# A change to a kernel

A Trainium2 kernel in Tile. Each change is traced through the code before it is run; then its result is given, and at the end why.

## The inputs

From the reference program:

~~~python
D_MODEL = 1024
BATCH = 1
SEQ = 256
DEPTH = 2
N_EVEN = (DEPTH + 1) // 2
N_ODD = DEPTH // 2
GROUP_WIDTH = D_MODEL // 2
RET_HEADS = 4
RET_HEAD_DIM = GROUP_WIDTH // RET_HEADS
RET_W = RET_HEADS * RET_HEAD_DIM
RET_THETA = 10000.0
DIFF_HEADS = 4
DIFF_HEAD_DIM = GROUP_WIDTH // (2 * DIFF_HEADS)
DIFF_V_DIM = 2 * DIFF_HEAD_DIM
DIFF_QK_W = 2 * DIFF_HEADS * DIFF_HEAD_DIM
DIFF_V_W = DIFF_HEADS * DIFF_V_DIM
ROPE_THETA = 500000.0
DIFF_ROT_DIM = DIFF_HEAD_DIM // 4
MLA_HEADS = 4
MLA_Q_RANK = 256
MLA_KV_RANK = 128
MLA_NOPE = 64
MLA_ROPE = 32
MLA_V = GROUP_WIDTH // MLA_HEADS
GLA_HEADS = 4
GLA_K_DIM = GROUP_WIDTH // 2 // GLA_HEADS
GLA_V_DIM = GROUP_WIDTH // GLA_HEADS
GLA_K_W = GLA_HEADS * GLA_K_DIM
GLA_V_W = GLA_HEADS * GLA_V_DIM
GLA_GATE_RANK = 16
GLA_TAU = 16.0
CHUNK = 64
Q_BLOCK = 128
N_GROUPS = 4
EXPERTS_PER_GROUP = 8
N_EXPERTS = N_GROUPS * EXPERTS_PER_GROUP
TOP_K_IN_GROUP = 2
D_EXPERT = 512
MOE_BLOCK = 128
ALPHA = (2.0 * DEPTH) ** 0.25
def setup_inputs(seed=0):
    out = dict(first_inputs(seed))
    for name, value in second_inputs(seed + 1).items():
        if name != "x":
            out[name + "_2"] = value
    return out
def setup_inputs(seed=0):
    import zlib
    import numpy as np
    out = dict(_drawn_inputs(seed))
    spreads = {}
    factors = {'ev_lk1': 6.237,
     'ev_lq2': 6.317,
     'ev_lk2': 2.933,
     'ev_subln': 8.0,
     'od_q_norm': 8.0,
     'od_w_uq': 3.669,
     'od_kv_norm': 8.0,
     'od_gla_w2_f': 4.565,
     'od_gla_w2_b': 4.024,
     'od_gla_norm': 8.0,
     'moe_b_grp': 8.0,
     'moe_b_exp': 8.0,
     'pool_scale_2': 8.0,
     'hgrn_norm_g_2': 8.0}
    for name, (base, spread) in spreads.items():
        noise = np.random.default_rng([zlib.crc32(name.encode()), seed]).standard_normal(out[name].shape)
        drawn = base * np.exp(spread * noise) if base else spread * noise
        out[name] = __import__('jax').numpy.asarray(drawn.astype(out[name].dtype))
    for name, factor in factors.items():
        out[name] = (out[name] * factor).astype(out[name].dtype)
    return out
~~~

## The kernel

This version passes the check below. Parts that the changes do not touch are left out, as marked.

~~~python
import math
from contextlib import ExitStack, contextmanager
import numpy as np
import concourse.bass as bass
import concourse.tile as tile
from concourse import mybir
F32 = mybir.dt.float32
F32R = mybir.dt.float32r
I32 = mybir.dt.int32
U32 = mybir.dt.uint32
AF = mybir.ActivationFunctionType
ALU = mybir.AluOpType
# ... lines 13 to 15 left out
P = 128
# ... lines 17 to 26 left out
QUARTERS = [(0, 0), (0, 1), (1, 0), (1, 1)]
HALVES = [(0, 0), (1, 0), (0, 1), (1, 1)]
class Net:
    def __init__(self, tc, es, A, ring=6):
        self.tc, self.nc, self.A = tc, tc.nc, A
        nc = self.nc
        pool = lambda name, bufs, **k: es.enter_context(tc.tile_pool(name=name, bufs=bufs, **k))
# ... lines 34 to 39 left out
        self.acc = pool("acc", 1, space=PSUM)
# ... lines 41 to 45 left out
        self.turn, self.slots = 0, []
# ... lines 47 to 70 left out
    def phase(self, slots=""):
        with ExitStack() as es:
            pool = lambda name, bufs: es.enter_context(self.tc.tile_pool(name=self.nm(name), bufs=bufs, reuse_waits="tile"))
# ... lines 74 to 81 left out
        self.turn, self.slots = 0, []
    def nm(self, s):
        self.n += 1
        return f"{s}_{self.n}"
    def load(self, src):
        slots = self.slots or [(self.ring, "w")]
# ... lines 88 to 97 left out
        elif tag[0] == "m":
            t = pool.tile([P, 2048], F32, tag=tag, name=self.nm("w"), bufs=1)
        else:
            t = pool.tile([P, KC, T], F32R, tag=tag, name=self.nm("w"), bufs=3)
# ... lines 102 to 117 left out
    def exp_ln(self, t):
        nc = self.nc
        a = nc.scalar.activation(t, t, AF.Exp, scale=-1.0)
        self.tc.add_manual_dep(a.ins, self.tables.ins.name, NO_SYNC, reason="tables")
        nc.scalar.activation(t, t, AF.Ln, bias=1.0)
    def split(self, src, n=2048, late=False):
# ... lines 124 to 126 left out
        def part(eng, a, b):
            c = slice(a, b)
            r.append(eng.tensor_tensor(lo[:, c], src[:, c], hi[:, c].bitcast(F32), ALU.subtract))
# ... lines 130 to 170 left out
    def new_xT(self):
        self.x2 = self.sb.tile([P, KC, 2, T], F32R, tag="x2", name=self.nm("x2"), bufs=1)
# ... lines 173 to 179 left out
    def put_T(self, src, blk, k0, xT):
# ... lines 181 to 185 left out
        self.fence(nc.scalar.copy(dh, pt), nc.vector.tensor_tensor(dl, pt, dh.bitcast(F32), ALU.subtract))
# ... lines 187 to 191 left out
    def load_offset(self, i):
# ... lines 193 to 196 left out
        self.nc.gpsimd.tensor_tensor(two[32:40], raw[32:40], two[32:40].bitcast(F32), ALU.subtract)
    def turned(self, out, src, j):
        self.nc.tensor.matmul(out, src, self.ident, is_transpose=True, start=j == 0, stop=False, skip_group_check=True)
    def residual(self, acc, xf, pieces=QUARTERS):
# ... lines 201 to 203 left out
    def keep_busy(self, bank, n, any=None):
        bank = bank.rearrange("p a b -> p (a b)") if len(bank.shape) == 3 else bank
        for _ in range(n):
            self.nc.tensor.matmul(bank, self.zero, self.any if any is None else any, start=True, stop=True)
    def new_xf(self):
        return self.sb.tile([P, 4, P], F32, tag="xf", name=self.nm("xf"), bufs=4)
    def norm(self, acc, ln, parts, out=None, plan=None, order=QUARTERS, first=None, idle=0):
        nc, sm = self.nc, self.sm
        V, S, G = nc.vector, nc.scalar, nc.gpsimd
# ... lines 213 to 224 left out
        def gained(blk, h):
            V.scalar_tensor_tensor(z[blk][:, h], acc[blk][h], mv[blk][:, 0:1], gain[h], ALU.subtract, ALU.mult)
        def scaled(blk, h):
            S.activation(z[blk][:, h], z[blk][:, h], AF.Copy, scale=rs[blk])
        def last(blk, h):
            V.scalar_tensor_tensor(z[blk][:, h], z[blk][:, h], rs[blk], offset[:, h], ALU.mult, ALU.add)
            (S if h else nc.sync).dma_start(out[blk * P:(blk + 1) * P, h * 512:(h + 1) * 512], z[blk][:, h])
        def busy(blk, h, n):
            pts[blk, h] = self.bank([4, P])
            self.keep_busy(pts[blk, h], n)
        def turn(blk, h):
            if (blk, h) not in pts:
                pts[blk, h] = self.bank([4, P])
            for j in range(4):
                self.turned(pts[blk, h][:, j], z[blk][:, h, j * P:(j + 1) * P], j)
            nc.tensor.matmul(pts[blk, h], offset, self.pick[:, 4 * h:4 * h + 4].unsqueeze(2).to_broadcast([P, 4, P]),
                             start=False, stop=True, skip_group_check=True)
        def whole(blk, h, eng=S):
            xf[blk][h] = self.new_xf()
            return eng.copy(xf[blk][h], pts[blk, h]) if eng is S else V.tensor_copy(xf[blk][h], pts[blk, h])
        def hi(blk, h):
            S.copy(xT[0][:, 4 * h:4 * h + 4, blk * P:(blk + 1) * P], pts[blk, h])
        def lo(blk, h):
            dh, dl = (x[:, 4 * h:4 * h + 4, blk * P:(blk + 1) * P] for x in xT)
            return V.tensor_tensor(dl, pts[blk, h], dh.bitcast(F32), ALU.subtract)
# ... lines 250 to 321 left out
    def ffn(self, pre, ln_i, out=None):
        with self.phase():
# ... lines 324 to 336 left out
            def do_down(c, hh, hl, pieces):
# ... lines 338 to 340 left out
                for blk, h in pieces:
                    s = slice((c % 2) * D + h * 512, (c % 2) * D + h * 512 + 512)
                    bs = slice(blk * P, (blk + 1) * P)
                    self.mm3(acc[blk][h], (hh[:, bs], hl[:, bs]), (dh[:, s], dl[:, s]), False, c == NFC - 1, skip_group_check=True)
# ... lines 345 to 347 left out
            def summed(h, bank):
                nc.vector.tensor_reduce(h, bank.rearrange("p i t -> p t i"), AX.X, ALU.add)
            def parted(h):
                hh = self.pb.tile([P, T], F32R, tag="hh", name=self.nm("hh"), bufs=KEPT)
                hl = self.pb.tile([P, T], F32R, tag="hl", name=self.nm("hl"), bufs=KEPT)
                two = nc.scalar.copy(hh, h), nc.vector.tensor_tensor(hl, h, hh.bitcast(F32), ALU.subtract)
# ... lines 354 to 359 left out
            for blk in range(2):
                bs = slice(blk * P, (blk + 1) * P)
# ... lines 362 to 364 left out
            for c in range(1, NFC):
# ... lines 366 to 369 left out
                for g, t in enumerate((sl, h)):
                    ps = self.ps.tile([P, 2, T], F32, tag="ps", name=self.nm("gu"))
                    for k in range(KC):
                        s = slice((g * KC + k) * P, (g * KC + k + 1) * P)
                        nc.tensor.matmul(ps, wh[:, s], x2[:, k], start=k == 0, stop=False, skip_group_check=True)
                        nc.tensor.matmul(ps[:, 0], wl[:, s], xh[:, k], start=False, stop=k == KC - 1, skip_group_check=True)
# ... lines 376 to 378 left out
                    if c == 1 and g == 0:
                        pt = self.bank([T])
# ... lines 381 to 402 left out
    def router_weights(self, wr, br):
        nc = self.nc
        w = self.ep.tile([P, KC * 40], F32, tag="wr", name=self.nm("wr"), bufs=1)
        nc.sync.dma_start(w, wr)
        bb = self.ep.tile([P, 40], F32, tag="br", name=self.nm("br"), bufs=1)
        nc.sync.dma_start(bb, br.to_broadcast([P, 40]))
        return w, bb
    def router(self, w):
# ... lines 411 to 413 left out
        L, M, R, G = tile([40], "L"), tile([32], "M", F32R), tile([32], "R"), tile([32], "G")
        cnt = sm.tile([1, 32], F32, tag="r_cnt", name=self.nm("cnt"))
        b = {}
        def logits(xf, blk, h):
            if blk == h == 0:
                bank = self.acc.tile([P, 512], F32, tag="a00", name=self.nm("pl"))
                b["pl"] = bank[:, 0:80].rearrange("p (b e) -> p b e", b=2)
                b["pr"] = bank[:, 80:176].rearrange("p (b e) -> p b e", b=3)
# ... lines 422 to 430 left out
        def choose():
            nc.vector.tensor_tensor(L, b["pl"], bb.unsqueeze(1).to_broadcast([P, 2, 40]), ALU.add)
            b["gm"], gi = top(L[:, :, 0:8], "g")
            V = tile([32], "V")
# ... lines 435 to 455 left out
        def odds():
            gm, em = b["gm"], b["em"]
            d, ge = b["d"], b["ge"] = tile([1], "d"), tile([4], "ge")
            nc.vector.tensor_tensor(ge, L[:, :, 0:4], gm[:, :, 0:1].to_broadcast([P, 2, 4]), ALU.subtract)
            nc.vector.tensor_tensor(d, em[:, :, 1:2], em[:, :, 0:1], ALU.subtract)
            nc.scalar.activation(ge, ge, AF.Exp)
            nc.scalar.activation(d, d, AF.Exp)
        def gates():
            d, ge, oh = b["d"], b["ge"], b["oh"]
            gs, s1, w1 = tile([1], "gs"), tile([1], "s1"), tile([1], "w1")
            nc.vector.tensor_reduce(gs, ge, AX.X, ALU.add)
            nc.vector.tensor_scalar(s1, d, 1.0, ALPHA, ALU.add, ALU.mult)
            nc.vector.tensor_tensor(s1, s1, gs, ALU.mult)
# ... lines 469 to 474 left out
        def more():
            nb = sm.tile([1, 33], F32, tag="r_nb", name=self.nm("nb"))
            nc.vector.tensor_scalar(nb[:, 0:32], cnt, 64.5, None, ALU.is_gt)
            for c in (128.5, 192.5):
                nc.vector.scalar_tensor_tensor(nb[:, 0:32], cnt, c, nb[:, 0:32], ALU.is_gt, ALU.add)
            nc.vector.tensor_reduce(nb[:, 32:33], nb[:, 0:32], AX.X, ALU.add)
            nbi = sm.tile([1, 33], I32, tag="r_nbi", name=self.nm("nbi"))
            nc.vector.tensor_copy(nbi, nb)
            return nbi
        return logits, choose, rank, ranked, count, odds, gates, more
    def turn_x(self, xf, blk, h):
        pt = self.bank([512])
        for j in range(4):
            self.nc.tensor.transpose(pt[:, j * P:(j + 1) * P], xf[blk][h][:, j], self.ident)
        return pt.rearrange("p (q k) -> p k q", k=KC)
    def gather_mm(self, pg, S, xr, q, start, stop):
        per = pg.shape[1]
        for j in range(per):
            for i, v in enumerate(xr):
                for b in range(2):
                    self.nc.tensor.matmul(pg[:, j], v[:, b, q * per + j], S[:, b], start=start and j + i + b == 0,
                                          stop=stop and i == len(xr) - 1 and b == 1, skip_group_check=True)
    def gather_out(self, pg, xg, q):
        per = pg.shape[1]
        dst = xg[:, q * per:(q + 1) * per]
        if q % 2:
            self.nc.vector.tensor_copy(dst, pg)
        else:
            self.nc.scalar.copy(dst, pg)
    def gather(self, S, n, xr, xg, q, s=0):
        pg = self.bank([512 // n, n])
        self.gather_mm(pg, S, xr, q, True, True)
        self.gather_out(pg[:, :, s:], xg[:, :, s:], q)
    def slot_map(self, S, gcol, h=None):
        nc = self.nc
        n = gcol.shape[-1]
        pt = self.ps.tile([P, 2 * P + n], F32, tag="ps", name=self.nm("pst"))
        for b in range(2):
            nc.tensor.transpose(pt[:, b * P:(b + 1) * P], S[:, b], self.ident)
        for b in range(2):
            nc.tensor.matmul(pt[:, 2 * P:2 * P + n], S[:, b], gcol[:, b], start=b == 0, stop=b == 1)
        maps = []
        for i in range(n):
            ST = self.pb.tile([P, 2, P], F32R, tag="ST", name=self.nm("ST"), bufs=3)
            gs = self.pb.tile([P, 1], F32, tag="gs", name=self.nm("gs"), bufs=3)
            for o in range(n):
                src, dst = (slice(64 * k, 64 * k + 64) if n == 2 else slice(0, P) for k in (i, o))
                for c in (nc.vector.tensor_copy(ST[dst], pt[src, 0:2 * P].rearrange("p (b t) -> p b t", b=2)),
                          nc.vector.tensor_copy(gs[dst], pt[src, 2 * P + i:2 * P + i + 1])):
                    if h is not None:
                        self.tc.add_manual_dep(c.ins, h.ins.name, NO_SYNC, reason="h first")
            maps.append((ST, gs))
        return maps
    def expert_in(self, pu, i, xg, ws):
        for half, w in enumerate(ws):
            for k in range(4):
                for j in range(2):
                    self.nc.tensor.matmul(pu[64 * j:64 * j + 64, i], xg[:, 4 * half + k], w[k][:, 256 * j:256 * j + 256],
                                          start=half + k == 0, stop=half == 1 and k == 3)
    def expert_act(self, pu):
# ... lines 535 to 541 stand in the diff
        ph = self.ps.tile([P, 2, P], F32, tag="ps", name=self.nm("ph"))
        for c in range(2):
            nc.tensor.transpose(ph[:, c], h.rearrange("p (f c) -> p c f", c=2)[:, c], self.ident)
# ... lines 545 to 551 stand in the diff
            for c in range(2):
# ... lines 553 to 563 stand in the diff
            y = self.pb.tile([P, 512], F32R, tag=f"y{jj}", name=self.nm("y"), bufs=1)
            nc.scalar.activation(y[r], py[r], AF.Copy, scale=gs[r])
            nc.vector.scalar_tensor_tensor(y[o], py[r], gs[r], y[r].bitcast(F32), ALU.mult, ALU.subtract)
            ys.append(y)
        return ys
    def combine(self, acc, ST, ys, which=QUARTERS):
# ... lines 570 to 579 stand in the diff
        n = len(tiles)
        for i, t in enumerate(tiles):
            m = 4 // n
            v = src.rearrange("p k (j f) -> p (k j) f", f=512)[:, m * i:m * i + m]
            self.nc.sync.dma_start(t.rearrange("p (q f) -> p q f", f=512), v)
        return [t[:, 512 * q:512 * q + 512] for t in tiles for q in range(4 // n)]
    def expert_stream(self, wg, wu, wd):
        vg = wg.rearrange("e (p k) f -> e p k f", p=P)
        vu = wu.rearrange("e (p k) f -> e p k f", p=P)
        vd = wd.rearrange("e (j p c) n -> e j p c n", j=2, p=P)
        return vg, vu, vd, [src for e in range(wg.shape[0]) for src in
                            (vg[e, :, 0:4], vg[e, :, 4:8], vu[e, :, 0:4], vu[e, :, 4:8], vd[e, 0], vd[e, 1])]
    def parted_tiles(self, tag):
        if tag == "h":
            return [self.wk.tile([P, 2048], F32R, tag="wh", name=self.nm("w")).bitcast(F32)]
        if tag == "n":
            return [self.sb.tile([P, 2, 512], F32, tag="n", name=self.nm("w")).rearrange("p a b -> p (a b)") for _ in range(2)]
        return [self.new_xf().rearrange("p a b -> p (a b)") for _ in range(4)]
    def load_early(self, tiles, router, *w):
        if not self.early:
            self.routes = self.router_weights(*router)
        for c in tiles:
            t = [self.shared_tile()] if c == "e" else self.x_halves()
            for t in t:
                self.early.append(self.load_tiles(self.expert_stream(*w)[3][1 + len(self.early)], [t]))
    def share_tile(self, n):
        self.lasting = ExitStack()
        self.ep = self.lasting.enter_context(self.tc.tile_pool(name=self.nm("ep"), bufs=n, reuse_waits="tile"))
    def free_tile(self):
        if self.ep:
            self.lasting.close()
            self.ep = None
    def shared_tile(self):
        return self.ep.tile([P, 2048], F32, tag="e", name=self.nm("e"))
    def moe(self, slots, pre, *a):
        with self.phase(slots):
            f = self._moe(pre, *a)
        self.free_tile()
        return f
    def _moe(self, pre, wg, wu, wd, ln_i):
        nc, tc = self.nc, self.tc
        E = wg.shape[0]
        vg, vu, vd, stream = self.expert_stream(wg, wu, wd)
        loaded, self.early = self.early, []
        self.turn = len(loaded)
        first = stream[0]
        del stream[:1 + self.turn]
        def fetch(n):
            for _ in range(min(n, len(stream))):
                if len(stream) <= 6 * (E - 9):
                    self.turn += next(i for i in range(len(self.slots)) if self.slots[(self.turn + i) % len(self.slots)][0])
                pool, tag = self.slots[self.turn % len(self.slots)]
                if pool:
                    loaded.append(self.quarters(self.load(stream.pop(0))))
                else:
                    self.turn += 1
                    loaded.append(self.load_tiles(stream.pop(0), self.parted_tiles(tag)))
        w = self.routes
        fetch(len(self.slots) - 3 - self.turn)
        def one_hot(e0, R):
            S = self.pb.tile([P, 2, 4, 64], F32R, tag="S", name=self.nm("S"))
            for b in range(2):
                nc.vector.tensor_tensor(S[:, b], self.iota1.unsqueeze(1).to_broadcast([P, 4, 64]),
                                        R[:, b, e0:e0 + 4].unsqueeze(2).to_broadcast([P, 4, 64]), ALU.is_equal)
            return S
# ... lines 645 to 647 left out
        flat = lambda S: S.rearrange("p b e s -> p b (e s)")
        logits, choose, rank, ranked, count, odds, gates, more = self.router(w)
        xr = [self.wk.tile([P, 2, KC, P], F32R, tag="wl", name=self.nm("xr")) for _ in range(2)]
        AC, V = nc.scalar, nc.vector
        b0 = {}
        def plan(xf, turn, whole):
# ... lines 654 to 656 left out
                    x0.append(self.sb.tile([P, 2, 512], F32, tag="n", name=self.nm("x0")).rearrange("p a b -> p (a b)").rearrange("p (k f) -> p k f", k=KC))
                AC.copy(half(x0[blk], h), pt[blk, h])
            def hi(blk):
                AC.copy(xr[0][:, blk], x0[blk])
            def lo(blk):
                V.tensor_tensor(xr[1][:, blk], x0[blk], xr[0][:, blk].bitcast(F32), ALU.subtract)
            pt, x0 = {}, []
            for h in range(2):
                whole(0, h)
                logits(xf, 0, h)
                turn(1, h)
            whole(1, 0)
            whole(1, 1, V)
            pt[0, 0] = self.turn_x(xf, 0, 0)
            logits(xf, 1, 0)
            logits(xf, 1, 1)
            raw(0, 0)
            for q in QUARTERS[1:]:
                pt[q] = self.turn_x(xf, *q)
                raw(*q)
            hi(0)
            choose()
            acc = b0["acc"] = self.accs()
            self.residual(acc, xf, QUARTERS[1:3])
            R = b0["R"] = rank()
            odds()
            hi(1)
            ranked()
            S0 = self.pb.tile([P, 2, 64], F32, tag="sl", name=self.nm("S0"), bufs=1)
            V.tensor_tensor(S0, self.iota1.unsqueeze(1).to_broadcast([P, 2, 64]), R[:, :, 0:1].to_broadcast([P, 2, 64]), ALU.is_equal)
            self.residual(acc, xf, QUARTERS[3:])
            count()
            xg = b0["xg"] = xg_tile()
            for g in range(2):
                pg = self.bank([4, 64])
                for k in range(4):
                    for b in range(2):
                        nc.tensor.matmul(pg[:, k], x0[b][:, 4 * g + k], S0[:, b], start=k + b == 0, stop=b == 1, skip_group_check=True)
                (V.tensor_copy if g else AC.copy)(xg[:, 4 * g:4 * g + 4, 0:64], pg)
            self.residual(acc, xf, QUARTERS[:1])
            b0["S"] = one_hot(0, R)
            b0["G"] = gates()
            for blk in range(2):
                lo(blk)
            b0["nbi"] = more()
        def overflow():
            total = nc.values_load(nbi[0:1, 32:33], min_val=0, max_val=96)
            with tc.If(total > 0):
                ov = [self.sb.tile([P, 2, 512], F32, tag="n", name=self.nm("ov")) for _ in range(2)]
                for t in ov:
                    nc.vector.memset(t, 0.0)
                ow = self.wk.tile([P, 2048], F32R, tag="wh", name=self.nm("ow")).bitcast(F32)
                with tc.For_i(0, E, 1) as e:
                    n_e = nc.values_load(nbi[0:1, bass.ds(e, 1)], min_val=0, max_val=3)
                    with tc.For_i(0, n_e, 1) as b:
                        rb = self.pb.tile([P, 2], F32, tag="orb", name=self.nm("orb"))
                        bv = self.pb.tile([P, 1], F32, tag="obv", name=self.nm("obv"))
                        gc = self.pb.tile([P, 2, 1], F32, tag="ogc", name=self.nm("ogc"))
                        nc.vector.tensor_copy(rb, R[:, :, bass.ds(e, 1)])
                        nc.vector.tensor_copy(gc, G[:, :, bass.ds(e, 1)])
# ... lines 717 to 723 stand in the diff
                        self.gather(oS[:, :, 0], 64, xr, ox, 0)
                        (ST, gs), = self.slot_map(flat(oS).bitcast(F32), gc)
                        def again(v, k):
                            for i in range(2):
                                src = v[bass.ds(e, 1), :, 4 * i:4 * i + 4] if k == 4 else v[bass.ds(e, 1), i]
                                nc.scalar.dma_start(ow.rearrange("p (k f) -> p k f", k=k), src.rearrange("o p k f -> (o p) k f"))
                                yield self.quarters(ow)
                        pu = self.bank([2, 256])
                        for i, v in enumerate((vg, vu)):
                            self.expert_in(pu, i, ox, again(v, 4))
                        hT = self.expert_turn(self.expert_act(pu)[0])
                        y = self.expert_down(hT, again(vd, 2), gs)
                        for i in range(2):
                            for j in range(2):
                                po = self.bank([512])
                                nc.tensor.matmul(po, ST[:, i], y[j], start=True, stop=True)
                                nc.vector.tensor_tensor(ov[i][:, j], ov[i][:, j], po, ALU.add)
                for i in range(2):
                    for j in range(2):
                        nc.tensor.matmul(acc[i][j], self.ident, ov[i][:, j], start=False, stop=False, skip_group_check=True)
        pre(plan=plan)
        self.load_offset(ln_i)
        loaded.insert(0, self.load_tiles(first, self.parted_tiles("h")))
        fetch(3)
        acc, R, S, xg, G, nbi = (b0[k] for k in ("acc", "R", "S", "xg", "G", "nbi"))
        nxt, pend = None, None
        for e in range(E):
            fetch(6 - len(loaded))
            ws = [loaded.pop(0) for _ in range(6)]
            if e == E - 1:
                self.slots = []
                self.prepare(True)
                ln = self.load_gain(ln_i)
            i = e % 4
            if i == 0 and nxt:
                S, xg = nxt
            x_e = xg[:, :, 64 * i:64 * i + 64]
            with tc.manual_schedule(engines={PE}):
                pu = self.bank([2, 256])
# ... lines 763 to 769 stand in the diff
                if i == 0:
                    nxt = (one_hot(e + 4, R), xg_tile()) if e + 4 < E else None
                if i % 2 == 0:
                    maps = self.slot_map(flat(S[:, :, i:i + 2]).bitcast(F32), G[:, :, e:e + 2], last)
                ST, gs = maps[i % 2]
                ahead, then = [], []
                if nxt:
                    ahead.append(lambda: self.gather(flat(nxt[0]), 256, xr, nxt[1], i))
                if pend:
                    add = [lambda q=q: self.combine(acc, *pend, [q]) for q in QUARTERS]
                    n = 1 if nxt else 2
                    ahead += add[:n]
                    then += add[n:]
                if e == 0:
                    three = [lambda q=q: self.gather(flat(S), 256, xr, xg, q, 64) for q in range(4)]
                    ahead, then, end = three[:1], three[1:2], three[2:] + ahead
                for f in ahead:
                    f()
# ... lines 788 to 794 stand in the diff
        return lambda **k: self.norm(acc, ln, [lambda b=b: self.combine_last(acc, *pend, b) for b in range(2)], idle=12, **k)
    def pair(self):
        self.pairs = 1 - self.pairs
        return [self.acc.tile([P, 512], F32, tag=f"a{self.pairs}{h}", name=self.nm("pr")) for h in range(2)]
    def granule_tok(self, x, k0, outs, first, last, blks=(0, 1), w=None, **k):
        n = outs[0].shape[-1]
        wh, wl = w or self.take()
        for blk in blks:
            bs = slice(blk * P, (blk + 1) * P)
            for j in range(4):
                s = slice(j * n, (j + 1) * n)
                self.mm3(outs[blk], (x[0][:, k0 + j, bs], x[1][:, k0 + j, bs]), (wh[:, s], wl[:, s]),
                         first and j == 0, last and j == 3, **k)
    def granule_feat(self, x, k0, outs, first, last):
        wh, wl = self.take()
        for c in range(4):
            for j in range(4):
                s = slice(j * 512 + c * P, j * 512 + c * P + P)
                self.mm3(outs[c // 2][:, c % 2], (wh[:, s], wl[:, s]), (x[0][:, k0 + j], x[1][:, k0 + j]),
                         first and j == 0 and c % 2 == 0, last and j == 3, skip_group_check=True)
    def first_slab(self, pre, n=512, whole=False):
        self.pairs = 1
        o = [t[:, :n] for t in self.pair()]
        def first(x, blk, h, i, end, ks=range(4)):
            for k in () if h else ks:
                w = self.ready[k // 4][i % 2]
                j = k % 4 * n
                self.nc.tensor.matmul(o[blk], x[i // 2][:, k, blk * P:(blk + 1) * P], w[:, j:j + n], start=i == k == 0, stop=end and k == KC - 1)
        xf, x = pre(first=first)
        for _ in range(1 + whole):
            self.take()
        return xf, x, o
    def rest_slab(self, x, o):
        self.granule_tok(x, 4, o, False, True)
    def slab(self, x, between=(), n=512, feat=False):
        o = [t[:, :n] for t in self.pair()]
        if feat:
            o = [t.rearrange("p (c t) -> p c t", c=2) for t in o]
        f = self.granule_feat if feat else self.granule_tok
        f(x, 0, o, True, False)
        for g in between:
            g()
        f(x, 4, o, False, True)
        return o
    def out_proj(self, mT, ks, acc, ends=None, late=True, both=False):
        skip = dict(skip_group_check=True)
        o = lambda h: [acc[0][h], acc[1][h]]
        if both:
            v = self.take()
            zero = lambda b: self.granule_tok(mT, 4 * ks, o(0), False, not ends, (b,), v, **skip)
        else:
            self.granule_tok(mT, 4 * ks, o(0), False, not ends, **skip)
        w = self.take(late and not ends)
        one = lambda b: self.granule_tok(mT, 4 * ks, o(1), False, not ends, (b,), w, **skip)
        if not ends and both:
            return [lambda b=b: (zero(b), one(b)) for b in range(2)]
        if not ends:
            return [lambda b=b: one(b) for b in range(2)]
        for b in range(2):
            one(b), ends(b)
    def bank(self, shape):
        return self.ps.tile([P] + shape, F32, tag="ps", name=self.nm("ps"))
    def evac(self, dst, src, i, scale=1.0):
        if i % 2:
            return self.nc.vector.tensor_scalar(dst, src, float(scale), None, ALU.mult)
        return self.nc.scalar.activation(dst, src, AF.Copy, scale=float(scale))
# ... lines 861 to 868 left out
    def mean_square_scale(self, z, heads, width, eps, center):
# ... lines 870 to 872 left out
        for blk in range(2):
            for h in range(heads):
                st = sm.tile([P, 6], F32, tag="mss", name=self.nm("mss"), bufs=4)
# ... lines 876 to 883 left out
    def softmax_parts(self, s, scale):
# ... lines 885 to 887 left out
        e = self.pb.tile([P, 2, T], F32, tag="sme", name=self.nm("sme"), bufs=4)
        nc.vector.tensor_reduce(m, s, AX.X, ALU.max)
        nc.vector.tensor_scalar(m, m, -float(scale), None, ALU.mult)
        for b in range(2):
            nc.scalar.activation(e[:, b], s[:, b], AF.Exp, bias=m[:, b:b + 1], scale=float(scale), accum_out=l[:, b:b + 1])
# ... lines 893 to 895 left out
    def transpose_p(self, p):
        nc = self.nc
        pt = self.bank([2, T])
# ... lines 899 to 904 left out
    def rope_tok(self, z, cs, heads, half, eng=None):
        eng = eng or self.nc.gpsimd
        t = self.pb.tile([P, 4, heads, half], F32, tag="rope", name=self.nm("rope"), bufs=1)
        for b in range(2):
# ... lines 909 to 911 left out
            t = self.pb.tile([P, 4, heads, half], F32, tag="rope", name=self.nm("rope"), bufs=1)
            for i, (u, v) in enumerate(((x1, c), (x2, s), (x2, c), (x1, s))):
                eng.tensor_tensor(t[:, i], u, v, ALU.mult)
            eng.tensor_tensor(x1, t[:, 0], t[:, 1], ALU.subtract)
# ... lines 916 to 920 left out
    def _mixer0(self, pre, ln_i, early=lambda t: None):
        nc, A = self.nc, self.A
        pb, p1 = self.pb, self.p1
# ... lines 924 to 943 left out
        def decays(last):
# ... lines 945 to 947 left out
            for h in range(4):
                t = pb.tile([P, 2, T], F32, tag="sme", name=self.nm("dtmp"), bufs=4)
# ... lines 950 to 956 left out
        def lam():
# ... lines 958 to 960 left out
            nc.gpsimd.tensor_tensor(nlam, ls[:, 1:2], ls[:, 0:1], ALU.subtract)
# ... lines 962 to 969 left out
        def turn(z, zT):
            for h2 in range(2):
                pt = self.bank([2, T])
# ... lines 973 to 979 left out
        def scores(h):
            e, r = [], []
            for i in range(2):
                rows = slice(64 * i, 64 * i + 64)
                s = self.bank([2, T])
# ... lines 985 to 990 left out
            for b in range(2):
                nc.scalar.activation(e[0][:, b], e[0][:, b], AF.Copy, scale=r[0][:, b:b + 1])
# ... lines 993 to 996 left out
        def values(p, v, o, h):
            if not o:
                o[0] = pb.tile([P, 2, 512], F32, tag="dqk", name=self.nm("o"))
            po = self.bank([2, P])
# ... lines 1001 to 1012 left out
        def rotary(i, o2):
            cb = rot[:, 0].unsqueeze(1).to_broadcast([P, 2, T])
            sb = rot[:, 1].unsqueeze(1).to_broadcast([P, 2, T])
            for c2 in range(2):
                z = qk[:, i, 2 * c2:2 * c2 + 2]
                zs = o2[c2]
                zz = pb.tile([P, 2, T], F32, tag="sme", name=self.nm("zz"), bufs=4)
# ... lines 1020 to 1023 left out
        def ret_scores(h):
            st = self.bank([2, T])
            for sb in range(2):
                nc.tensor.matmul(st[:, sb], kT[:, h, sb * P:(sb + 1) * P], qT[:, h], start=True, stop=True)
            rT[h] = pb.tile([P, 2, T], F32, tag="sme", name=self.nm("rpT"), bufs=4)
            nc.vector.scalar_tensor_tensor(rT[h], st, float(RET_SCALE), decay[h], ALU.mult, ALU.mult)
        def ret_norm():
            o = ro[0]
            mean, rs = self.mean_square_scale([o[:, 0], o[:, 1]], 4, P, EPS_LN, True)
            for b in range(2):
                for h in range(4):
                    sl = o[:, b, h * P:(h + 1) * P]
                    nc.vector.tensor_scalar(sl, sl, mean[:, 4 * b + h:4 * b + h + 1], rs[:, 4 * b + h:4 * b + h + 1], ALU.subtract, ALU.mult)
# ... lines 1037 to 1061 left out
        acc = self.accs()
# ... lines 1063 to 1076 left out
    def decay_sums(self, g, cum, rev):
        out = []
        for b in range(2):
            ps = self.bank([3, P])
# ... lines 1081 to 1084 left out
    def decay_factors(self, g, cum, qT, kT, rev, scale, most, lim):
        nc, pb = self.nc, self.pb
        sums = self.decay_sums(g, cum, rev)
        mid = pb.tile([P, T], F32, tag="mid", name=self.nm("mid"))
        e = pb.tile([P, 4, T], F32, tag="dfe", name=self.nm("dfe"), bufs=1)
        for b in range(2):
            bs = slice(b * P, (b + 1) * P)
# ... lines 1092 to 1094 left out
            for j in range(2):
                nc.scalar.activation(e[:, order[j], bs], m23[:, j], AF.Exp, scale=float(scale))
        nc.scalar.activation(e[:, 0], mid, AF.Exp, scale=float(scale))
        nc.scalar.activation(e[:, 1], mid, AF.Exp, scale=-float(scale))
# ... lines 1099 to 1108 left out
    def decay_scores(self, f, heads, rev):
        banks = [self.bank([2, T]) for _ in heads]
        q, k, x2, x3 = range(4)
        for F in banks:
            self.nc.tensor.matmul(F.rearrange("p a (c t) -> p (a c) t", t=P), self.zero, self.any, start=True, stop=False, skip_group_check=True)
        def piece(part, sb, lhs, s, rhs, t):
            for rows, F in zip(heads, banks):
                self.nc.tensor.matmul(F[part, sb, t], f[rows, lhs, s], f[rows, rhs, t], start=False, stop=False, skip_group_check=True)
        for b in range(2):
            for c in range(2):
                o = 128 * b + 64 * c
                far = slice(o, o + 64)
                for h in range(2):
                    s = slice(o + 32 * h, o + 32 * h + 32)
                    near = slice(o, o + 32) if rev else slice(o + 32, o + 64)
                    piece(slice(64 * c + 32 * h, 64 * c + 32 * h + 32), b, k, s, q, far if (h == 1) == rev else near)
            h0, h1 = slice(128 * b, 128 * b + 64), slice(128 * b + 64, 128 * b + 128)
            s, t = (h1, h0) if rev else (h0, h1)
            piece(slice(64, 128) if rev else slice(0, 64), b, x2, s, x2, t)
        b0, b1 = slice(0, 128), slice(128, 256)
        s, t = (b1, b0) if rev else (b0, b1)
        piece(slice(0, 128), 1 if rev else 0, x3, s, x3, t)
# ... lines 1131 to 1142 left out
    def decay_exact(self, n, g, cum, qT, kT, rev, scale, heads):
        nc, tc, pb = self.nc, self.tc, self.pb
        sums = self.decay_sums(g, cum, rev)
        C = pb.tile([P, T], F32, tag="dxc", name=self.nm("dxc"), bufs=1)
# ... lines 1147 to 1149 left out
        for _ in heads:
            SF.append(pb.tile([P, 2, T], F32, tag="sme", name=self.nm("sf"), bufs=4))
            nc.vector.memset(SF[-1], 0.0)
        blocks = lambda z: z.rearrange("p (n i) -> p n i", i=64)
        with tc.For_i(0, n, 1) as j:
# ... lines 1155 to 1160 left out
            w = pb.tile([P, T], F32, tag="dxw", name=self.nm("dxw"), bufs=1)
            nc.vector.tensor_tensor(blocks(w), blocks(C), cj.to_broadcast([P, 4, 64]), ALU.subtract)
            nc.vector.tensor_scalar(w, w, 0.0, None, ALU.min)
            nc.scalar.activation(w, w, AF.Exp, scale=float(scale))
            nc.vector.tensor_tensor(w, w, qT, ALU.mult)
            nc.vector.tensor_tensor(blocks(w), blocks(w), kj.to_broadcast([P, 4, 64]), ALU.mult)
            for (rows, _), sf in zip(heads, SF):
                ps = self.bank([T])
                nc.tensor.matmul(ps, self.ones[rows], w[rows], start=True, stop=True)
                for b in range(2):
                    for c in range(2):
                        s = slice(128 * b + 64 * c, 128 * b + 64 * c + 64)
                        nc.vector.scalar_tensor_tensor(sf[:, b, s], ps[:, s], oh[:, c:c + 1], sf[:, b, s], ALU.mult, ALU.add)
        mask = pb.tile([P, 2, T], F32, tag="sme", name=self.nm("maskx"), bufs=4)
        nc.vector.memset(mask, 0.0)
        for b in range(2):
            for c in range(2):
                p = slice(64 * c, 64 * c + 64)
                t = slice(128 * b + 64 * c, 128 * b + 64 * c + 64)
# ... lines 1180 to 1189 left out
    def _mixer1(self, pre, ln_i, early=lambda t: None):
        nc, A = self.nc, self.A
        pb, p1 = self.pb, self.p1
# ... lines 1193 to 1223 left out
        def gates():
# ... lines 1225 to 1228 left out
            for b in range(2):
                pz = self.bank([512])
# ... lines 1231 to 1234 left out
        def latents():
            _, rq = self.mean_square_scale([c[:, b, 0:256] for b in range(2)], 1, 256, EPS_RMS, False)
            _, rk = self.mean_square_scale([c[:, b, 256:384] for b in range(2)], 1, 128, EPS_RMS, False)
            for b in range(2):
                for (s, r, w) in ((slice(0, 256), rq, qn), (slice(256, 384), rk, kvn)):
                    nc.vector.scalar_tensor_tensor(c[:, b, s], c[:, b, s], r[:, b:b + 1], w, ALU.mult, ALU.mult)
            self.rope_tok(kr, cs16, 1, 16)
        def turn_latents():
            for b in range(2):
                pt = self.bank([3, P])
# ... lines 1245 to 1247 left out
        def expand(b):
            bs = slice(b * P, (b + 1) * P)
            pq = self.bank([4, 96])
# ... lines 1251 to 1253 left out
            for h2 in range(2):
                pk = self.bank([2, 192])
# ... lines 1256 to 1259 left out
        def turn(i, z):
            for h2 in range(2):
                pt = self.bank([2, T])
# ... lines 1263 to 1267 left out
        def scores(h):
            s = self.bank([2, T])
# ... lines 1270 to 1272 left out
            for b in range(2):
                nc.scalar.activation(e[:, b], e[:, b], AF.Copy, scale=r[:, b:b + 1])
# ... lines 1275 to 1277 left out
        def values(h):
            po = self.bank([T])
# ... lines 1280 to 1282 left out
            nc.vector.tensor_tensor(mT[1][:, h], po, mT[0][:, h].bitcast(F32), ALU.subtract)
        gT = p1.tile([P, 4, T], F32, name=self.nm("gT"))
        gvg = p2.tile([P, 2, 2, 512], F32, name=self.nm("gvg"))
        def turn_gqk(z):
            for j2 in range(2):
                pt = self.bank([2, T])
# ... lines 1289 to 1300 left out
        def decay(u):
            ch, d = u // 2, 1 - u % 2
            for j, F in enumerate(self.decay_scores(fs[u], [slice(64 * j, 64 * j + 64) for j in range(2)], d == 1)):
# ... lines 1304 to 1331 left out
        acc = self.accs()
# ... lines 1333 to 1340 left out
        with self.tc.If(steps > 0):
            for ch in range(2):
                for d in range(2):
                    self.decay_exact(steps, *args(d, ch), 1.0 / 16.0,
                                     [(slice(64 * j, 64 * j + 64), PT[2 * ch + j]) for j in range(2)])
# ... lines 1346 to 1356 left out
    def gated_heads(self, PT, vg, causal):
        nc, sm = self.nc, self.sm
        go = self.sb.tile([P, 2, 512], F32, tag="n", name=self.nm("go"))
        heads = [slice(h * P, (h + 1) * P) for h in range(4)]
        po = [self.bank([4, P]) for _ in range(2)]
# ... lines 1362 to 1366 left out
        for b in range(2):
            mv = sm.tile([P, 4, 2], F32, tag="ghv", name=self.nm("ghv"))
            for h in range(4):
                st = sm.tile([P, 6], F32, tag="mss", name=self.nm("mss"), bufs=4)
# ... lines 1371 to 1379 left out
    def log_sigmoid(self, out, z, bias=None):
        nc = self.nc
        t = self.pb.tile([P, 512], F32, tag="sme", name=self.nm("lst"), bufs=4)
# ... lines 1383 to 1388 left out
        nc.vector.scalar_tensor_tensor(out, out, 0.0, t, ALU.min, ALU.subtract)
# ... lines 1390 to 1392 left out
    def _mixer2(self, pre, layer, ln_i):
        nc, A = self.nc, self.A
        pb, p1 = self.pb, self.p1
# ... lines 1396 to 1417 left out
        if layer:
            dd = p1.tile([P, 2, 4], F32, name=self.nm("lbd"))
            lt = p1.tile([P, 2, 4], F32, name=self.nm("lbt"))
            nc.gpsimd.tensor_tensor(dd[:, 0], lbp[:, 1], lbp[:, 0], ALU.subtract)
            nc.gpsimd.tensor_tensor(dd[:, 1], lbp[:, 0], lbp[:, 1], ALU.subtract)
            nc.scalar.activation(lt, dd, AF.Abs)
            self.exp_ln(lt)
            nc.vector.scalar_tensor_tensor(lt, dd, 0.0, lt, ALU.min, ALU.subtract)
            ldiff = p1.tile([P, 4], F32, name=self.nm("ldiff"))
            nc.vector.tensor_tensor(ldiff, lt[:, 1], lt[:, 0], ALU.subtract)
# ... lines 1428 to 1430 left out
        def gates(o2):
            for c2 in range(2):
                hs = slice(2 * c2, 2 * c2 + 2)
                z, out = o2[c2], lf[:, hs]
                t = pb.tile([P, 2, T], F32, tag="sme", name=self.nm("lsf"), bufs=4)
# ... lines 1436 to 1438 left out
                nc.vector.scalar_tensor_tensor(out, z, 0.0, t, ALU.min, ALU.subtract)
                if not layer:
                    nc.scalar.activation(kT[:, hs], kT[:, hs], AF.Exp, scale=-1.0)
                    continue
                for j in range(2):
                    h = 2 * c2 + j
                    nc.scalar.activation(kT[:, h], kT[:, h], AF.Exp, scale=-1.0, bias=lt[:, 1, h:h + 1])
# ... lines 1446 to 1452 left out
        def turn_gates(b):
            pt = self.bank([512])
# ... lines 1455 to 1464 left out
        def decay(h):
            F, = self.decay_scores(fs[h], [slice(0, P)], False)
            nc.vector.copy_predicated(PT[h], mask, F)
        pls = {}
        def means(gi):
            pp = self.bank([T])
            gs = slice(gi * P, (gi + 1) * P)
            nc.tensor.matmul(pp[:, 0:144], u[:, 0, gs], band[:, gi, 0:144], start=True, stop=False, skip_group_check=True)
            nc.tensor.matmul(pp[:, 128:256], u[:, 1, gs], band[:, gi, 144:272], start=False, stop=True, skip_group_check=True)
            pls[gi] = pb.tile([P, T], F32, tag="pl", name=self.nm("pl"))
            self.evac(pls[gi], pp, gi)
        def mapped(gi):
            py = self.bank([T])
            nc.tensor.matmul(py, pw[:, gi], pls[gi], start=True, stop=True)
            nc.scalar.activation(mT[0][:, gi], py, AF.Copy, scale=psc[:, gi:gi + 1])
            nc.vector.scalar_tensor_tensor(mT[1][:, gi], py, psc[:, gi:gi + 1], mT[0][:, gi].bitcast(F32), ALU.mult, ALU.subtract)
# ... lines 1481 to 1501 left out
        acc = self.accs()
# ... lines 1503 to 1505 left out
        skip = dict(skip_group_check=True)
# ... lines 1507 to 1509 left out
        with self.tc.If(steps > 0):
            for h in range(4):
                self.decay_exact(steps, *args(h), 1.0, [(slice(0, P), PT[h])])
# ... lines 1513 to 1521 left out
    def start(self, src):
        def pre(first):
# ... lines 1524 to 1528 left out
            halves = [slice(0, 1024), slice(1024, 2048)]
            with self.tc.manual_schedule():
                def load_x(blk, h, eng=nc.sync):
                    eng.dma_start(x[blk][:, h], src[blk * P:(blk + 1) * P, h * 512:(h + 1) * 512])
                def turn(blk, h):
                    pt = pts[blk, h] = self.bank([4, P])
                    for j in range(4):
                        nc.tensor.transpose(pt[:, j], x[blk][:, h, j * P:(j + 1) * P], self.ident)
                def x_parts(h):
# ... lines 1538 to 1540 left out
                    for blk in range(2):
                        nc.vector.tensor_tensor(dst[blk][1], pts[blk, h], dst[blk][0].bitcast(F32), ALU.subtract)
# ... lines 1543 to 1545 left out
                def w_parts(i, c):
                    hi, lo = self.ready[i]
                    nc.scalar.copy(hi[:, c], w[i][:, c])
                    nc.vector.tensor_tensor(lo[:, c], w[i][:, c], hi[:, c].bitcast(F32), ALU.subtract)
# ... lines 1550 to 1581 left out
                for i, c in enumerate(halves):
# ... lines 1583 to 1625 left out
    same, up = r // 64 == i // 64, i >= 64
# ... lines 1627 to 1757 left out
~~~

## The check

Each version is built for the chip and then run in the instruction-level simulator with its race detector on. The run must end, and the outputs must be finite and agree with the reference within bounds. A version can fail by a data race, a semaphore race, a deadlock, NaN or inf, wrong values, a read of memory that it has not written, or a refusal by the build. The simulator fills memory that was never written with NaN and refuses most reads of bytes that still belong to an earlier tile. Tile gives a tile its slot at its first write; tiles of one tag take their slots in the order in which the code first writes them, while other ready work may be reordered; a deadlock over slots is found when the kernel is built. The race detector takes semaphore waits and drains, with what follows from them, as order. Queue order serves between TensorE's matmuls and transposes, except in the row-tile case below; on another engine it does not order a compute instruction's write after an earlier compute instruction's read, whatever the distance. It also counts as data races, when nothing orders them, two engines on one PSUM bank and 32-partition quadrant, reads included; two matmuls from different row tiles of one tiling mode into one bank and quadrant; and two Pool instructions in which different Q7 cores both read or both write the same 16 partitions, the cores being counted from each operand's start partition. A wait on an engine's compute instruction covers its earlier compute instructions. Most reads of SBUF or PSUM bytes last written under another tensor's name are refused, padding included.

## Change 1, to the kernel above

~~~diff
--- before.py
+++ after.py
@@ -535,7 +535,7 @@
         nc = self.nc
         sl = self.pb.tile([P, 256], F32, tag="sl", name=self.nm("sl"), bufs=1)
         nc.scalar.activation(sl, pu[:, 0], AF.Silu)
-        h = self.pb.tile([P, 256], F32, tag="h", name=self.nm("h"))
+        h = self.pb.tile([P, 256], F32, tag="h", name=self.nm("h"), bufs=1)
         return h, nc.vector.tensor_tensor(h, sl, pu[:, 1], ALU.mult)
     def expert_turn(self, h):
         nc = self.nc
@@ -545,7 +545,20 @@
         hT = self.pb.tile([P, 2, P], F32, tag="hT", name=self.nm("hT"), bufs=1)
         nc.scalar.copy(hT, ph)
         return hT
-    def expert_down(self, hT, wd, gs, plain=False):
+    def expert_last(self, hT, wd, gs):
+        nc = self.nc
+        y = [self.pb.tile([P, 512], F32R, tag=f"y{i}", name=self.nm("y"), bufs=1) for i in range(2)]
+        for s in (slice(0, 256), slice(256, 512)):
+            py = self.bank([256])
+            for j, w in enumerate(wd):
+                for c in range(2):
+                    for jj in range(2):
+                        nc.tensor.matmul(py[64 * jj:64 * jj + 64], hT[:, c, 64 * j:64 * j + 64], w[2 * c + jj][:, s],
+                                         start=j + c == 0, stop=j + c == 2)
+            nc.scalar.activation(y[0][:, s], py, AF.Copy, scale=gs)
+            nc.vector.scalar_tensor_tensor(y[1][:, s], py, gs, y[0][:, s].bitcast(F32), ALU.mult, ALU.subtract)
+        return y
+    def expert_down(self, hT, wd, gs):
         nc = self.nc
         py = self.ps.tile([P, 512], F32, tag="ps", name=self.nm("py"))
         for j, w in enumerate(wd):
@@ -553,11 +566,6 @@
                 for jj in range(2):
                     nc.tensor.matmul(py[64 * jj:64 * jj + 64], hT[:, c, 64 * j:64 * j + 64], w[2 * c + jj],
                                      start=j + c == 0, stop=j + c == 2)
-        if plain:
-            yh, yl = (self.pb.tile([P, 512], F32R, tag=f"y{i}", name=self.nm("y"), bufs=1) for i in range(2))
-            nc.scalar.activation(yh, py, AF.Copy, scale=gs)
-            nc.vector.scalar_tensor_tensor(yl, py, gs, yh.bitcast(F32), ALU.mult, ALU.subtract)
-            return yh, yl
         ys = []
         for jj in range(2):
             r, o = (slice(64 * i, 64 * i + 64) for i in (jj, 1 - jj))
@@ -570,10 +578,11 @@
         for b, j in which:
             self.nc.tensor.matmul(acc[b][j], ST[:, b], ys[j], start=False, stop=False, skip_group_check=True)
     def combine_last(self, acc, ST, y, b):
-        for i, v in enumerate(y):
-            for j in range(2):
-                r = slice(64 * j, 64 * j + 64)
-                self.nc.tensor.matmul(acc[b][j], ST[r, b], v[r], start=False, stop=i == 1, skip_group_check=True)
+        for s in (slice(0, 256), slice(256, 512)):
+            for i, v in enumerate(y):
+                for j in range(2):
+                    r = slice(64 * j, 64 * j + 64)
+                    self.nc.tensor.matmul(acc[b][j][:, s], ST[r, b], v[r, s], start=False, stop=i == 1, skip_group_check=True)
     def quarters(self, t):
         return [t[:, 512 * q:512 * q + 512] for q in range(4)]
     def load_tiles(self, src, tiles):
@@ -717,7 +726,7 @@
                         nc.vector.tensor_copy(bv, self.iota1[:, bass.ds(b, 1)])
                         nc.vector.tensor_scalar(bv, bv, 64.0, None, ALU.mult)
                         nc.vector.tensor_scalar(rb, rb, bv, None, ALU.subtract)
-                        oS = self.pb.tile([P, 2, 2, 64], F32R, tag="S", name=self.nm("S"))
+                        oS = self.pb.tile([P, 2, 2, 64], F32R, tag="oS", name=self.nm("oS"), bufs=1)
                         for i in range(2):
                             nc.vector.tensor_scalar(oS[:, i], self.iota1.unsqueeze(1).to_broadcast([P, 2, 64]), rb[:, i:i + 1], None, ALU.is_equal)
                         ox = self.pb.tile([P, KC, 64], F32, tag="y0", name=self.nm("oxg"), bufs=1)
@@ -763,7 +772,7 @@
                 self.expert_in(pu, 0, x_e, ws[0:2])
                 self.expert_in(pu, 1, x_e, ws[2:4])
                 h, last = self.expert_act(pu)
-                if e == E - 3:
+                if e == E - 7:
                     self.combine(acc, *pend)
                     pend = None
                     overflow()
@@ -788,7 +797,7 @@
                 hT = self.expert_turn(h)
                 for f in then:
                     f()
-                pend = ST, self.expert_down(hT, ws[4:6], gs, e == E - 1)
+                pend = ST, (self.expert_last if e == E - 1 else self.expert_down)(hT, ws[4:6], gs)
                 if e == 0:
                     for f in end:
                         f()
~~~

### Trace

1. The diff, hunk by hunk.
 - `expert_act`: tile `h`, [P,256] F32, tag "h", goes from the default count of pool `pb` to `bufs=1`.
 - New `expert_last`: tiles y0/y1 [P,512] F32R, and two `bank([256])` PSUM tiles of tag "ps", one per 256-column half.
 - `expert_down`: the `plain` branch and its parameter go.
 - `combine_last`: each matmul is cut into column halves `s`.
 - `overflow`: `oS` moves from tag "S" to its own tag "oS", `bufs=1`.
 - The expert loop: the overflow point moves from `e == E - 3` to `e == E - 7`.
 - The last expert calls `expert_last` in place of `expert_down(..., True)`.

2. `expert_last`, shapes and coverage. For s = 0:256 the loop covers j in 0..1, c in 0..1, jj in 0..1, which is eight matmuls. The stationary operand is `hT[:, c, 64*j:64*j+64]` (128 x 64), the moving one `w[2*c+jj][:, s]` (128 x 256), and the outputs are partitions 0..63 and 64..127. `start=j + c == 0` is true once per jj, and the two jj outputs lie in different quadrants, so neither start clears the other's bits. `stop` is true at j=c=1. This is the sum of `expert_down`, halved. Each half has its own PSUM tile, so the second half's start touches another bank.

3. Can ScalarE and VectorE meet on one `py` bank? `nc.scalar.activation(y[0][:, s], py, ...)` writes y0, and the VectorE instruction reads `y[0][:, s]`, so it follows by data. PE's second half writes a second "ps" tile, and the Trainium skill's PSUM page limits collisions to the same bank and quadrant. Two live tiles do not share a bank. Operands are legal: VectorE has one PSUM tensor input, and its outputs are 4-byte in SBUF.

4. Are y0 and y1 free for e = 31? E is `N_EXPERTS`, 32. `nxt` becomes None at e = 28 because `e + 4 < E` fails, so at e = 31 `n = 2`, and all four combines of expert 30 stand in `ahead` and `then`, both run before `expert_last`. The old y readers precede the new first writes. This closes.

5. `combine_last`. For b = 0, s = 0:256, i = 0: j = 0 uses rows 0..63 into acc[0][0], and j = 1 uses rows 64..127 into acc[0][1]. The row tile of each bank is fixed by j, so two different row tiles never enter one bank here. All have `start=False`, so bits set earlier give addition. `v[r, s]` was written by `expert_last` over both halves and all 128 partitions. The stop on the first half has no effect on the numbers, and `skip_group_check=True` covers the check. ST carries both halves, since `slot_map` with n = 2 writes both `dst` ranges.

6. Tag "oS": 2*2*64*4 = 1024 bytes per partition. It is written whole by two `tensor_scalar` calls, i = 0 and 1, before `gather` and `slot_map` read it. If the default count is two, removing one h slot returns 256*4 = 1024 bytes, so the space balances. The move is needed: at e = 25, i = 1, S of experts 24..27 and `nxt` of 28..31 are both live.

7. What else is live at e = 25? `maps` made at e = 24 holds two ST and two gs tiles; maps[1] is still to be used. The inner `slot_map` takes n = 1, one more of each, which makes at most three against `bufs=3`. `pend` is combined and cleared before `overflow()`, so y0 serves `ox` and then the inner y. Tag "hT" is free, since the outer `hT` is made later. Tag "sl" is free once the outer product has read it.

8. Do the "n" and "wh" tiles that overflow takes still hold weights at e = 25? `fetch` skips pool-less slots once `len(stream) <= 6 * (E - 9)`, which is 138 of 192. Those tiles carry at most the first nine experts' pieces, consumed by about e = 9. This closes for the earlier position.

9. Tag "h" at e = 25. The code order is:
 - `h, last = self.expert_act(pu)`: the outer h is first written by VectorE and takes the one slot.
 - `if e == E - 7:` then `overflow()`.
 - inside, `hT = self.expert_turn(self.expert_act(pu)[0])`: a second tile of tag "h" is first written.
 - after overflow, `ahead`, then `hT = self.expert_turn(h)`, whose transposes `nc.tensor.transpose(ph[:, c], h.rearrange(...)...)` are the last readers of the outer h.
 Does the outer h release its slot before the inner first write? Its release depends on all its accessors, the transposes among them.

10. Can those transposes move ahead of the `If` block? The loop body stands in `tc.manual_schedule(engines={PE})`, so PE keeps code order: the overflow's matmuls come first, then the transposes of the outer h. The `If` is scheduled as one unit, so its inside cannot be interleaved with the outer transposes either. With one slot, the inner VectorE write waits for the outer release. That release waits for PE transposes behind the inner transposes and `expert_down` matmuls, which wait for the inner h. The cycle is closed.

11. Does the runtime condition spare it? `with tc.If(total > 0)` is decided on the device, but slots are assigned when the kernel is built, so the inner tile needs its slot even if no expert overflows. Ordinary experts raise no such question: the `pu` matmuls of e + 1 follow the transposes of e on PE, so one slot suffices there. The earlier version has the same nesting with the default count, which must be above one for h to have fitted.

12. Weighing: the halved down-projection, the halved last combine, the "oS" tag and the ST count all close. The one fault is tag "h" with `bufs=1`, while `overflow()` sits between the outer h's write and its transposes. It holds on every schedule and for every input, and it is met at the build, before any numbers exist. The forecast is a slot deadlock.

Verdict before the run: it deadlocks (chance of passing: 4 in 100).

### Result

The version deadlocked.

~~~text
DeadlockException: Deadlock detected!
Tile h_762_4192 (needed by I-4054, BassTileConditionalBlock from kernel.py::713) is waiting for a slot of tag 'h' of pool 'pb_230' (bufs=1); all of that tag's slots are held by h_747_4034.
If the tiles on a line above must be live at the same time, raise bufs= for their tag or give some of them another tag.
  line 1763, in kernel: with tile.TileContext(nc) as tc:
~~~

## Trying a fix

Steps 9 and 10 found it: h_747_4034 is the outer h at e = 25, and h_762_4192 is the inner one that I-4054, the overflow `If`, needs. Running `overflow()` before the outer `expert_act` separates their lifetimes without adding the 1024 bytes of a second slot.

~~~diff
--- before.py
+++ after.py
@@ -769,12 +769,12 @@
             x_e = xg[:, :, 64 * i:64 * i + 64]
             with tc.manual_schedule(engines={PE}):
+                if e == E - 7:
+                    self.combine(acc, *pend)
+                    pend = None
+                    overflow()
                 pu = self.bank([2, 256])
                 self.expert_in(pu, 0, x_e, ws[0:2])
                 self.expert_in(pu, 1, x_e, ws[2:4])
                 h, last = self.expert_act(pu)
-                if e == E - 7:
-                    self.combine(acc, *pend)
-                    pend = None
-                    overflow()
                 if i == 0:
                     nxt = (one_hot(e + 4, R), xg_tile()) if e + 4 < E else None
~~~

Expert 24's transposes now release h before the overflow, and the outer h of e = 25 follows the block. Expert 24 is combined first, so y0, y1 and one ST are free, and hT is free too. No tile or byte is added. The remaining risk is a second fault, in the weight slots or the new `expert_last`, that the deadlock hid; it looks smaller than the gain. Chance of passing: 85 in 100.

The patched version passed the check.

The run confirms that the slot cycle is gone; the patched version was not run on a chip. The patch cures the fault and keeps `bufs=1` and the overflow at e = 25. It gives up the room for expert 25's `expert_in` matmuls between expert 24's down-projection and its combine. A second "h" slot or a tag for the inner tile would also break the cycle, at 1024 bytes whose fit the printed lines do not show.

## Why change 1 failed

The rule comes from the message and the check: a tile holds its tag's slot until its last reader is done, and with `bufs=1` a tile of that tag that has to be first written before that reader can run needs a second slot. Before the change the nesting was the same, at `E - 3`. The default count for "h", set on a line left out, protected it and must exceed one.

On a chip. The build stops while the instructions are being ordered, so no program exists and nothing reaches a chip.

The trace in hindsight. The forecast was right. Step 9 decided it by setting the outer `h` write, the inner first write and the late transposes in order; step 10 closed the cycle. The counts hold: 1024 bytes for "oS" and for one "h" slot, 138 of 192 stream pieces, at most three ST tiles against `bufs=3`.

Step 10 takes the meaning of `tc.manual_schedule(engines={PE})` from its name. The order of first writes gives the same result without it: `ph` is a "ps" tile first written after the block's own "ps" tiles. Steps 6 and 11 lean on the default count of `pb`, which is left out.

The message confirms tag, count and holder. The patched version keeps the halved down-projection, the split `combine_last` and "oS", so those doubts are settled for the check.

To carry over. When a tag is cut to `bufs=1`, list every call that writes a tile of that tag, including those in a conditional block issued between another tile's write and its last read; a runtime condition does not spare the block its slot.
